# A change to a kernel

A Trainium2 kernel in raw Bass. Each change is traced through the code before it is run; then its result is given, and at the end why.

## The inputs

From the reference program:

~~~python
D_MODEL = 1024
BATCH = 1
SEQ = 256
DEPTH = 2
DN_HEADS = 8
DN_DK = 128
DN_DV = 128
DN_CONV = 4
DN_CHUNK = 64
SB_HEADS = 8
SB_DH = 64
SB_BLOCK = 128
D_FF = 3584
N_EXPERTS = 8
TOP_K = 2
MOE_BLOCK = 128
EPS = 1e-6
N_DENSE = (DEPTH + 1) // 2
N_MOE = DEPTH // 2
N_BRANCH = 2
DN_QK = DN_HEADS * DN_DK
DN_V = DN_HEADS * DN_DV
SB_W = SB_HEADS * SB_DH
_WIDTHS = (2 * DN_QK + DN_V, DN_V, DN_HEADS, DN_HEADS, SB_W, SB_W, SB_W, N_BRANCH * D_MODEL)
IN_COLS = sum(_WIDTHS)
SPLIT_AT = tuple(int(s) for s in np.cumsum(_WIDTHS)[:-1])
N_A_LAYERS = DEPTH // 2
N_B_LAYERS = DEPTH - N_A_LAYERS
D_FF_2 = 2816
RMS_EPS = 1e-6
S5_GROUP_CH = 16
S5_GROUPS = D_MODEL // S5_GROUP_CH
S5_STATE = 64
DT_MIN = 0.001
DT_MAX = 0.1
N_HEADS = 16
HEAD_DIM = D_MODEL // N_HEADS
N_KV_HEADS = 4
Q_PER_KV = N_HEADS // N_KV_HEADS
CMP_LEN = 32
CMP_STRIDE = 16
CMP_HIDDEN = 2 * HEAD_DIM
SEL_LEN = 64
SEL_TOPN = 8
WIN = 512
WIN_QB = 128
SEL_QB = 64
N_BRANCH_2 = 3
ATTN_SCALE = HEAD_DIM ** -0.5
def setup_inputs(seed=0):
    out = dict(first_inputs(seed))
    for name, value in second_inputs(seed + 1).items():
        if name != "x":
            out[name + "_2"] = value
    return out
def setup_inputs(seed=0):
    import zlib
    import numpy as np
    out = dict(_drawn_inputs(seed))
    spreads = {}
    factors = {'dn_out_norm': 4.417,
     'router_b': 4.964,
     'ffn1_norm_2': 4.886,
     'mix_norm_2': 6.028,
     'ffn2_norm_2': 5.365,
     's5_a_re_2': 64.0,
     's5_a_im_2': 2.705,
     's5_log_dt_2': 2.775,
     's5_b_re_2': 3.764,
     's5_b_im_2': 3.806,
     's5_c_re_2': 3.769,
     's5_c_im_2': 3.762,
     'kv_norm_2': 8.0,
     'k_norm_cmp_2': 36.566,
     'k_norm_slc_2': 8.0,
     'k_norm_win_2': 8.0,
     'cmp_pos_k_2': 8.0,
     'q_norm_2': 8.0,
     'cmp_pos_v_2': 8.0}
    for name, (base, spread) in spreads.items():
        noise = np.random.default_rng([zlib.crc32(name.encode()), seed]).standard_normal(out[name].shape)
        drawn = base * np.exp(spread * noise) if base else spread * noise
        out[name] = __import__('jax').numpy.asarray(drawn.astype(out[name].dtype))
    for name, factor in factors.items():
        out[name] = (out[name] * factor).astype(out[name].dtype)
    return out
~~~

## The kernel

This version passes the check below. Parts that the changes do not touch are left out, as marked.

~~~python
from contextlib import ExitStack
import concourse.bass as bass
from concourse import mybir
import numpy as np
F32 = mybir.dt.float32
U32 = mybir.dt.uint32
F32R = mybir.dt.float32r
ALU = mybir.AluOpType
ACT = mybir.ActivationFunctionType
AX = mybir.AxisListType.X
P = 128
TOK = 256
NT = TOK // P
D = 1024
KT = D // P
# ... lines 16 to 24 left out
QH = 16
# ... lines 26 to 28 left out
RING = 6
UNIT = 2048
TWO_PI = 2 * np.pi
def columns(spec):
    at, out = 0, {}
    for name, width in spec:
# ... lines 35 to 38 left out
CC = columns([("ident", 128), ("ones", 128), ("half_ones", 128), ("upper", 128), ("lower_strict", 128),
              ("key_after", 128), ("level0_lower", 128), ("level", 7 * 128), ("stick_mask", 384), ("iota", 8),
              ("cmp_add", NT * NCMP), ("cmp_mul", NT * NCMP), ("onehot", 511)])
PC = columns([("c", 8), ("ada_b", 96), ("norm_mix", 16), ("norm_ffn", 16), ("conv_w", 192), ("dn_out_norm", 2),
# ... lines 43 to 47 left out
LATER = 40
FIRST = 8
UN = columns([("ada0", FIRST), ("w_in0", 30), ("up0", 6), ("w_out0", 4), ("ffn", 3 * BLK1),
# ... lines 51 to 53 left out
NUNITS = UN["width"] + LATER
# ... lines 55 to 61 left out
def program(nc, A):
    ctx = ExitStack()
    with ctx:
        def sb(name, cols, dt=F32):
            return ctx.enter_context(nc.sbuf_tensor(name, [P, cols], dt))
        sems = {}
        def sem(name):
            if name not in sems:
                sems[name] = ctx.enter_context(nc.semaphore(name))
            return sems[name]
# ... lines 72 to 82 left out
        def at(name, count, stage=0, total=None):
            return sem(name), stage * (TOTAL[name] if total is None else total) + count
        with ExitStack() as plain:
            ring = [plain.enter_context(nc.sbuf_tensor(f"ring{r}", [P, UNIT], F32)) for r in range(RING)]
        ring_low = [sb(f"ring_low{r}", UNIT, F32R) for r in range(RING)]
        X = sb("x", KT * TOK)
        CON = sb("constants", CC["width"])
        PAR = sb("parameters", PC["width"])
        WORK = 28160
        HB, FSB, FGB = WORK, WORK + 2048, WORK + 3072
        with nc.sbuf_tensor("before_gathered", [P, 8192], F32), nc.sbuf_tensor("gathered", [P, 8192], F32) as GATHERED:
            pass
        with nc.sbuf_tensor("big", [P, WORK], F32) as BIG, nc.sbuf_tensor("tail", [P, 4096], F32) as TAIL:
            pass
        PARTS = sb("parts", WORK, F32R)
        TAIL_PARTS = sb("tail_parts", 4096, F32R)
        H = TAIL[:, 0:KT * TOK]
        FS = TAIL[:, 2048:3072]
        FG = TAIL[:, 3072:4096]
        RS = sb("inverse_rms", TOK)
        LNB = sb("log_mean_square", TOK)
        EPSB = sb("epsilon", 2)
        MOD = sb("modulation", 96)
        ADA_C = sb("silu_c", 8)
        NSC = sb("norm_scale", 8)
# ... lines 108 to 110 left out
        bank = [PS[:, b * 512:(b + 1) * 512] for b in range(8)]
# ... lines 112 to 117 left out
        def con(name, width=128, extra=0, p0=0, pn=P):
            return CON[p0:p0 + pn, CC[name] + extra:CC[name] + extra + width]
        def par(name, width, extra=0, p0=0, pn=P):
            return PAR[p0:p0 + pn, PC[name] + extra:PC[name] + extra + width]
        ident = con("ident")
        ones = con("ones")
# ... lines 124 to 132 left out
        ZB, VT = CONV + 2048, HB + 1024
        SP = (FSB, CONV + 5120, SBQ, SBQ + 768)
# ... lines 135 to 147 left out
        QB, OB, LG, PT, CPT = 0, 2048, 4096, 10240, HB
# ... lines 149 to 157 left out
        def big(off, width, p0=0, pn=P):
            if off >= WORK:
                return TAIL[p0:p0 + pn, off - WORK:off - WORK + width]
            return BIG[p0:p0 + pn, off:off + width]
        def parts(off, width):
            if off >= WORK:
                return TAIL_PARTS[:, off - WORK:off - WORK + width]
            return PARTS[:, off:off + width]
        def w_high(room, n):
            return room[n % 2]
        def h_high(room):
            return room[2]
        ROOM = ROOM_MIX = (SLOT["E"], SLOT["D"], SLOT["F"])
# ... lines 171 to 176 left out
        SPLITS, SPLIT_BLOCKS = {}, {}
        splits = blocks_before = 0
        for name, count in (("w_in0", 0), ("ffn", BLK1), ("w_in1", 0), ("ffn1_0", BLK2), ("ffn2_0", BLK2), ("ffn1_1", BLK2),
                            ("ffn2_1", BLK2)):
            SPLITS[name], SPLIT_BLOCKS[name] = splits, blocks_before
            splits += 3 * count if count else PROJECTIONS
            blocks_before += count
        INPUTS = {name: i for i, name in enumerate(SPLITS)}
        def unit_role(p):
            return (p % 2, p // 2) if p < 4 else (2, 0) if p == 4 else ((p - 5) % 3, 2 + (p - 5) // 3)
        def turned(area, b):
            return parts(area + b % 2 * 512 + TOK, TOK)
        MOE = UN["moe"]
# ... lines 190 to 198 left out
            return (blocks - 3) // 2
        tab_dram = A["tab"]
        HID = (6 * 512, 7 * 512 + 384)
        MIX_UNITS = 12
# ... lines 203 to 208 stand in the diff
                return s, big(ADA_SLOTS[0][s], UNIT), (n // 2 + 1 if s == 0 else n // 2 + 1 if n < 10 else n - 4)
            m = n - MIX_UNITS
            s = m % 4
            return s, big(ADA_SLOTS[1][s], UNIT), (5, 7, 0, 0)[s] + m // 4 + 1
        def ada_sum(n):
# ... lines 214 to 217 left out
            return (big(27648, TOK), big(27904, TOK), RS[:, :], LNB[:, :], SM[:, 960:960 + TOK], big(FSB, TOK))[n]
# ... lines 219 to 225 left out
            stage_no[who] = stage_no.get(who, 0) + 1
            eng.drain().then_inc(sem("stage_done"), 1)
            eng.wait_ge(sem("stage_done"), 4 * stage_no[who])
        stage = ctx.enter_context(nc.Block())
# ... lines 230 to 242 stand in the diff
                    sp.wait_ge(sem("unit_done"), m * RING + (r + 1 - RING))
                    sp.dma_start(ring[r][:, :], A["wall"][m * RING + (r + LATER)]).then_inc(sem(f"loaded{r}"), 16)
            for n in range(whole * RING, MOE):
                sp.wait_ge(sem("unit_done"), n - RING + 1)
                sp.dma_start(ring[n % RING][:, :], A["wall"][n + LATER]).then_inc(sem(f"loaded{n % RING}"), 16)
            def pair_half(q, i, unit, k_half):
                r = (MOE + q) % RING
                sp.wait_ge(sem("unit_done"), i * 84 + (MOE + q - RING + 1))
                sp.dma_start(view(ring[r], 0, [[1024, 2], [1, 1024]]),
                             A["wall"][bass.ds(i * 84 + (unit + LATER), 2), :, k_half * 1024:(k_half + 1) * 1024]
                             .rearrange("u p c -> p u c")).then_inc(sem(f"loaded{r}"), 16)
            def expert_units(i, e):
                for b in range(BLK1):
# ... lines 256 to 264 left out
                    sp.wait_ge(sem("unit_done"), i * 84 + (MOE + q + 2 - RING + 1))
                    sp.dma_start(ring[r][:, :], A["wall"][i * 84 + (here + w2_at(b) + LATER)]).then_inc(sem(f"loaded{r}"), 16)
            pair_half(0, 0, MOE, 0)
            pair_half(1, 0, MOE, 1)
            with sp.Fori(0, EXPERTS // 2 - 1) as i:
# ... lines 270 to 275 left out
            for n in range(rest, first * RING):
                sp.wait_ge(sem("unit_done"), n - RING + 1)
                sp.dma_start(ring[n % RING][:, :], A["wall"][n + LATER]).then_inc(sem(f"loaded{n % RING}"), 16)
            units = UN["width"]
            whole = units // RING
            with sp.Fori(first, whole) as m:
                for r in range(RING):
                    sp.wait_ge(sem("unit_done"), m * RING + (r + 1 - RING))
                    sp.dma_start(ring[r][:, :], A["wall"][m * RING + (r + LATER)]).then_inc(sem(f"loaded{r}"), 16)
            for n in range(whole * RING, units):
                sp.wait_ge(sem("unit_done"), n - RING + 1)
                sp.dma_start(ring[n % RING][:, :], A["wall"][n + LATER]).then_inc(sem(f"loaded{n % RING}"), 16)
            for b in range(4):
                sp.wait_ge(sem("result"), b + 1)
                sp.dma_start(A["out"][:, b * 512:(b + 1) * 512], X[:, b * 512:(b + 1) * 512]).then_inc(sem("stored"), 16)
            sp.wait_ge(sem("stored"), 64)
        @stage.tensor
        def _(pe):
            def arrived(n, more=0):
                pe.wait_ge(sem(f"loaded{n % RING}"), more * 16 + 16 * (n // RING + 1))
            def tile(n, k):
                return ring[n % RING][:, k * P:(k + 1) * P]
            def cols_unit(n, dst, kt=KT, tiles=2, src=H, rounds=0, width=TOK, src_off=0, normed=None):
                arrived(n, rounds)
                for t in range(tiles):
                    for k in range(kt):
                        if normed is not None and t == 0:
                            pe.wait_ge(*at("normed", k + 1, normed))
                        mm = pe.matmul(dst(t), tile(n, k * tiles + t),
                                       src[:, src_off + k * width:src_off + (k + 1) * width],
                                       start=(k == 0), stop=(k == kt - 1))
                mm.then_inc(sem("unit_done"), 1)
            def half(b, t):
                return bank[b][:, t * TOK:(t + 1) * TOK]
            def norm(i, b):
                for t in range(KT):
                    if t % 2 == 0:
                        pe.wait_ge(*at("norm_sq", t // 2 + 1, SUMMED.index(i)))
                    mm = pe.matmul(half(b, 0), ones, big(SQ0 + t * TOK, TOK), start=(t == 0), stop=(t == KT - 1))
                mm.then_inc(sem("norm_sum"), 1)
            def ada():
                for n in range(FIRST):
# ... lines 318 to 324 stand in the diff
            def ada_later(first, count, o, col):
                pe.wait_ge(sem("ada_weighed"), (first + count) * WEIGH_OPS)
                for n in range(count):
                    for t in range(2):
                        c = col + 2 * n + t
                        mm = pe.matmul(o[:, c:c + 1], ada_sum(first + n)[:, t * P:(t + 1) * P], ones[:, 0:1], start=True, stop=True)
                mm.then_inc(sem("ada_summed"), 1)
            def product(o, high, low, in_high, in_low, start, stop, **kw):
# ... lines 333 to 335 left out
            def cols_split(n, dst, room, first=None):
                for t in range(2):
                    for k in range(KT):
                        if first is not None and t == 0 and k % 2 == 0:
                            pe.wait_ge(*at("h_low", k // 2 + 1, INPUTS[first]))
                        c = (k * 2 + t) * P
                        mm = product(dst(t), parts(w_high(room, n) + c, P), ring_low[n % RING][:, c:c + P],
                                     parts(h_high(room) + k * TOK, TOK), parts(HB + k * TOK, TOK), k == 0, k == KT - 1)
                mm.then_inc(sem("unit_done"), 1)
            def project(l):
                for k in range(KT):
                    pe.wait_ge(*at("normed", k + 1, 2 * l))
                    for n in range(NT):
                        mm = pe.matmul(bank[6][:, n * 16:n * 16 + 16], H[:, k * TOK + n * P:k * TOK + (n + 1) * P],
                                       par("w_ba", 16, l * 128 + k * 16), start=(k == 0 and n == 0), stop=(k == KT - 1),
                                       skip_group_check=True)
                    if k % 2:
                        mm.then_inc(sem("ba"), 1)
                with pe.Fori(0, 3) as i:
                    for u in range(RING):
                        pe.wait_ge(sem("evac"), l * 30 + i * RING + u + 1)
                        pe.wait_ge(sem("w_low"), i * RING + (SPLITS[f"w_in{l}"] + u + 1))
                        cols_split(UN[f"w_in{l}"] + u, lambda t: half(u, t), ROOM_MIX, f"w_in{l}" if u == 0 else None)
                for p in range(18, PROJECTIONS):
                    pe.wait_ge(sem("evac"), l * 30 + p + 1)
                    pe.wait_ge(sem("w_low"), SPLITS[f"w_in{l}"] + p + 1)
                    cols_split(UN[f"w_in{l}"] + p, lambda t: half(p % RING, t), ROOM_MIX)
                    if 20 <= p < 24:
                        qk_sums(l, p - 20)
            def qk_sums(l, j):
                pe.wait_ge(*at("qk_sq", j // 2 + 1, l, 2))
                for c in range(2):
                    if j:
                        pe.wait_ge(*at("qk_log", 2 * j + c - 1, l, 8))
                    pe.matmul(bank[6 + c][:, :], ones, big(SLOT["A"] + (2 * j + c) * 512, 512), start=True, stop=True)\
                        .then_inc(sem("qk_sum"), 1)
            def qkc(which, h, n):
# ... lines 373 to 378 stand in the diff
                for b in range(4):
                    pe.matmul(bank[b][:, :], ones, big(SLOT["A"] + b * 512, 512), start=True, stop=True).then_inc(sem("gr"), 1)
                pe.wait_ge(*at("qk_normed", 2, l, 2))
                pe.wait_ge(*mixer("cum_read", l))
# ... lines 383 to 452 left out
                def o_sum(b):
                    pe.wait_ge(*at("o_sq", b + 1, l, 4))
                    pe.matmul(bank[4 + b][:, :], ones, big(SLOT["E"] + b * 512, 512), start=True, stop=True).then_inc(sem("o_sum"), 1)
# ... lines 456 to 543 left out
            def down(n, par2, first=False, rounds=0):
# ... lines 545 to 550 left out
                mm.then_inc(sem("unit_done"), 1)
            def slots_up(i, q, k_half, block, xh, xl):
# ... lines 553 to 560 left out
                mm.then_inc(sem("unit_done"), 1)
            def slots_down(i, q, block, b, acc):
# ... lines 563 to 572 left out
                mm.then_inc(sem("unit_done"), 1)
# ... lines 574 to 604 left out
            def dense_up(i, q, block):
# ... lines 606 to 613 left out
                mm.then_inc(sem("unit_done"), 2)
# ... lines 615 to 633 left out
            def ffn_split(name, blocks, base, room):
                n, sp0, b0 = UN[name], SPLITS[name], SPLIT_BLOCKS[name]
                def step(p, i=0):
# ... lines 637 to 642 left out
                    pe.wait_ge(sem("w_low"), i * RING + (sp0 + p + 1))
                    if which < 2:
                        if b > 1:
                            pe.wait_ge(sem("gated"), i * 2 + (base + b - 1))
                        cols_split(n + p, lambda t: half(2 * (b % 2) + which, t), room, name if p == 0 else None)
                    else:
                        pe.wait_ge(sem("g_low"), i * 2 + (b0 + b + 1))
                        def out(o, f):
                            c = (f * KT + o) * P
                            g = (b % 2) * 512 + f * TOK
                            return product(half(4 + o // 2, o % 2), parts(w_high(room, n + p) + c, P),
                                           ring_low[r][:, c:c + P], parts(FSB + g, TOK), parts(FGB + g, TOK),
                                           p == 4 and f == 0 and o % 2 == 0, True, skip_group_check=True)
# ... lines 656 to 667 left out
                        mm.then_inc(sem("unit_done"), 1)
                for p in range(5):
                    step(p)
                with pe.Fori(0, loop_rounds(blocks)) as i:
                    for p in range(5, 11):
                        step(p, i)
                for p in range(5 + 6 * loop_rounds(blocks), 3 * blocks):
# ... lines 675 to 684 stand in the diff
                    pe.wait_ge(*at("qk_log", 8, l, 8))
                    ada_later(0, MIX_UNITS, bank[7], 64)
                delta(l)
                combine(l)
                norm(2 * l + 1, 7)
# ... lines 690 to 692 left out
                pe.wait_ge(*at("normed", 8, 3))
                for n in range(NT):
                    for k in range(KT):
                        mm = pe.transpose(bank[4 + 2 * n + k // 4][:, (k % 4) * P:(k % 4 + 1) * P],
                                          H[:, k * TOK + n * P:k * TOK + (n + 1) * P], ident)
                mm.then_inc(sem("hn_ps"), 1)
                for n in range(NT):
                    for k in range(KT):
                        mm = pe.matmul(bank[0][:, n * 8:n * 8 + 8], H[:, k * TOK + n * P:k * TOK + (n + 1) * P],
                                       par("router_w", 8, k * 8), start=(k == 0), stop=(k == KT - 1))
# ... lines 703 to 706 left out
                pe.matmul(bank[5][:, 8:16], ones, SM[:, MASK:MASK + 8], start=True, stop=False)
                pe.matmul(bank[5][:, 8:16], upper, SM[:, MASK + 8:MASK + 16], start=False, stop=True)
                for n in range(NT):
                    pe.matmul(bank[5][:, 16:24], ones, SM[:, MASK + 8 * n:MASK + 8 * n + 8], start=(n == 0), stop=(n == NT - 1))
                pe.matmul(bank[5][:, 128:256], ones, upper, start=True, stop=True).then_inc(sem("places"), 1)
                for half_e in range(2):
                    pe.wait_ge(sem("gate_diag"), half_e + 1)
                    for b in range(2):
                        mm = pe.matmul(bank[1 + 2 * half_e + b][:, :], ones, big(GD + half_e * 1024 + b * 512, 512), start=True, stop=True)
# ... lines 716 to 720 left out
                with pe.Fori(0, EXPERTS // 2) as i:
                    for j in range(2):
                        pe.wait_ge(sem("gather_low"), i * 2 + (j + 1))
                        pe.wait_ge(sem("gather_high"), i * 2 + (j + 1))
                        for k in range(KT):
                            for n in range(NT):
                                mm = pe.matmul(bank[4 + 2 * j + k // 4][:, (k % 4) * P:(k % 4 + 1) * P],
                                               big(HN + n * 1024 + k * P, P), BIG[:, bass.ds(i * 512 + (SEL + j * 256 + n * P), P)],
                                               start=(n == 0), stop=(n == NT - 1))
# ... lines 730 to 752 left out
            pe.wait_ge(*at("normed", 8, 6))
# ... lines 754 to 874 left out
            def weigh_values(i, r, hh):
# ... lines 876 to 881 left out
                pe.matmul(o, big(VN + br * 512 + g * 64, 64), big(pt_at(i, hh), TOK), start=(br == 0 and hh < 2), stop=False,
                          skip_group_check=True)
                mm = pe.matmul(o1, big(VN + br * 512 + 256 + g * 64, 64), big(pt_at(i, hh) + TOK, P), start=False, stop=False,
                               skip_group_check=True)
# ... lines 886 to 924 left out
        def _(ve):
            def lk(ins):
                link(ve, "vector_step", ins)
            def tt(out, a, b, op):
                return ve.tensor_tensor(out, a, b, op)
            def norm_v(i, scale_off, shift, dst=None, split=None, room=ROOM):
                dst = H if dst is None else dst
                def h_low(c):
                    ve.wait_ge(*at("h_high", c + 1, INPUTS[split]))
                    if split[:4] == "w_in":
                        ve.wait_ge(*at("ba", c + 1, i // 2))
                    tt(parts(HB + c * 512, 512), H[:, c * 512:(c + 1) * 512], parts(h_high(room) + c * 512, 512).bitcast(F32),
                       ALU.subtract).then_inc(sem("h_low"), 1)
                if split is not None:
                    w_low(UN[split], SPLITS[split] + 1, room)
                if i in SUMMED:
                    ve.wait_ge(*at("norm_rs", 1, SUMMED.index(i)))
                for t in range(KT):
                    w = NSC[:, t:t + 1] if scale_off is None else par(scale_off[0], 1, scale_off[1] + t)
                    ve.scalar_tensor_tensor(dst[:, t * TOK:(t + 1) * TOK], X[:, t * TOK:(t + 1) * TOK], w, RS[:, :],
                                            ALU.mult, ALU.mult).then_inc(sem("norm_scaled" if shift else "normed"), 1)
                    if split is not None and t % 2 and t > 1:
                        h_low(t // 2 - 1)
                if split is not None:
                    h_low(3)
                    w_low(UN[split] + 1, SPLITS[split] + 2, room)
            def w_low(n, count, room, i=0):
                ve.wait_ge(sem("w_high"), i * RING + count)
                r = n % RING
                tt(ring_low[r][:, :], ring[r][:, :], parts(w_high(room, n), UNIT).bitcast(F32), ALU.subtract)\
                    .then_inc(sem("w_low"), 1)
            def ffn_split_v(name, blocks, base, room, beside=None):
                n, sp0, b0 = UN[name], SPLITS[name], SPLIT_BLOCKS[name]
                def step(p, i=0):
                    which, b = unit_role(p)
                    g = (b % 2) * 512
                    if which == 1:
                        ve.wait_ge(sem("silu"), i * 2 + (base + b + 1))
                        ve.wait_ge(sem("unit_done"), i * RING + (n + p + 1))
# ... lines 964 to 983 left out
            def slots_low(i, q):
                ve.wait_ge(sem("x_high"), i * 84 + (q + 1))
                r = (MOE + q) % RING
                tt(ring_low[r][:, :], ring[r][:, :], parts(slot_at(q), UNIT).bitcast(F32), ALU.subtract).then_inc(sem("x_low"), 1)
# ... lines 988 to 992 left out
            def slots_gate(i, q, block):
                g = block % 2 * 512
                ve.wait_ge(sem("silu"), i * 28 + (BLK1 + block + 1))
                ve.wait_ge(sem("unit_done"), i * 84 + (MOE + q + 1))
                tt(FG[:, g:g + TOK], FS[:, g:g + TOK], bank[block % 2][:, TOK:2 * TOK], ALU.mult).then_inc(sem("gated"), 1)
            def slots_expert_v(i, e):
# ... lines 999 to 1017 left out
                ve.wait_ge(sem("unit_done"), i * 84 + (MOE + last + 1))
# ... lines 1019 to 1032 left out
            def dense_gate(i, q, block):
                g = block % 2 * 512
                ve.wait_ge(sem("silu"), i * 28 + (BLK1 + block + 1))
                ve.wait_ge(sem("unit_done"), i * 84 + (MOE + q + 1))
                tt(FG[:, g:g + 512], FS[:, g:g + 512], bank[2 * (block % 2) + 1][:, :], ALU.mult).then_inc(sem("gated"), 1)
            def dense_expert_v(i, e):
# ... lines 1039 to 1043 left out
                ve.wait_ge(sem("unit_done"), i * 84 + (MOE + last + 1))
# ... lines 1045 to 1061 left out
            a_re, a_im = par("a_re", 32), par("a_im", 32)
# ... lines 1063 to 1072 left out
            lk(ve.tensor_scalar(SM[:, RN:RN + 256], SM[:, RN:RN + 256], magic, None, ALU.subtract))
# ... lines 1074 to 1076 left out
            for part in (p1, p2, p3):
                lk(ve.scalar_tensor_tensor(SM[:, PH:PH + 256], SM[:, RN:RN + 256], -part, SM[:, PH:PH + 256], ALU.mult, ALU.add))
# ... lines 1079 to 1098 left out
            lk(tt(zi, zi, t1, ALU.subtract))
            lk(tt(zi, zi, den, ALU.mult))
            ve.wait_ge(sem("inputs"), 32)
            ve.wait_ge(sem("c_act"), 1)
            def weigh(u, done, rounds):
                ve.wait_ge(sem(f"loaded{u}"), rounds * 16 + 16 * (done // RING + 1))
                if not (isinstance(rounds, int) and done < 2):
                    ve.wait_ge(sem("unit_done"), rounds * RING + (done - 1))
                for k in range(KT):
                    acc = big(ACC + (2 * (u % 2) + k % 2) * TOK, TOK)
                    w = ring[u][:, k * TOK:(k + 1) * TOK]
                    if k < 2:
                        ve.tensor_scalar(acc, w, ADA_C[:, k:k + 1], None, ALU.mult).then_inc(sem("weighted"), 1)
# ... lines 1112 to 1121 stand in the diff
                done = n * WEIGH_OPS
                acc = (ada_sum(n), big(FSB + TOK, TOK) if n < MIX_UNITS else big(ADA_FFN + 28 * TOK, TOK))
                for k in range(KT):
                    if k < 2:
                        if n and k:
# ... lines 1127 to 1135 left out
            def mod_later(times, o, first, width):
                ve.wait_ge(sem("ada_summed"), times)
                lk(tt(MOD[:, first:first + width], o, par("ada_b", width, first), ALU.add))
            FFN_WEIGHS = dict(zip([1, 2, 3, 4, 5, 6] + [p for p in range(7, 39) if (p - 5) % 3 != 1], range(MIX_UNITS, LATER)))
# ... lines 1140 to 1145 stand in the diff
                    ve.wait_ge(*at("bank_out", b + 1, stage))
                else:
                    ve.wait_ge(sem("unit_done"), UN[name] + 3 * blocks)
# ... lines 1149 to 1157 stand in the diff
                lk(ve.reciprocal(SM[:, 0:16], SM[:, 0:16]))
                lk(tt(view(SM, 16, [[8, 2], [1, 8]]), view(bank[6], 8, [[16, 2], [1, 8]]),
                      view(PAR, PC["dt_bias"] + l * 16, [[8, 2], [1, 8]]), ALU.add))
                ve.scalar_tensor_tensor(SM[:, 32:48], SM[:, 16:32], -1.0, SM[:, 16:32], ALU.mult, ALU.max).then_inc(mixer("a_abs", l)[0], 1)
                if l:
                    mod_later(3, bank[7][:, 0:32], 64, 32)
                for p in range(2, 8):
                    w_low(UN[name] + p, SPLITS[name] + p + 1, ROOM_MIX)
# ... lines 1166 to 1186 left out
                for p in range(8, PROJECTIONS):
                    w_low(UN[name] + p, SPLITS[name] + p + 1, ROOM_MIX)
# ... lines 1189 to 1193 left out
                    elif p < 22:
                        x = (p - 20) * 2048
                        ve.wait_ge(*at("conv_silu", p - 19, l, 3))
                        tt(big(SLOT["A"] + x, 2048), big(CONV + x, 2048), big(CONV + x, 2048), ALU.mult).then_inc(sem("qk_sq"), 1)
                    elif p in (23, 24, 28, 29):
                        tap(2, (23, 24, 28, 29).index(p))
                    else:
                        x = (p - 26) * 2048
# ... lines 1202 to 1207 stand in the diff
                    mod_later(1, bank[7][:, 64:88], 16, 24)
                ve.tensor_scalar(RS[:, 0:P], con("upper"), 1.0, 1e30, ALU.subtract, ALU.mult)
                lk(ve.tensor_scalar(RS[:, P:2 * P], con("lower_strict"), 1.0, -1e30, ALU.subtract, ALU.mult))
                def chains(off, count):
# ... lines 1212 to 1217 left out
                for b in range(4):
                    x = b * 512
                    ve.wait_ge(*at("gr", b + 1, l, 4))
                    tt(chains(SLOT["B"] + x, 4), view(bank[b], 0, [[P, 4], [1, P]]), view(SM, 80 + 4 * b, [[1, 4], [0, P]]),
                       ALU.subtract).then_inc(sem("gr_read"), 1)
                    ve.wait_ge(*at("gr_read", b + 1, l, 4))
                    ve.scalar_tensor_tensor(chains(SLOT["C"] + x, 4), chains(SLOT["B"] + x, 4), 0.0, each(RS, P, 4),
                                            ALU.max, ALU.add).then_inc(sem("decay_arg"), 1)
                tt(SM[:, 112:128], SM[:, 96:112], SM[:, 80:96], ALU.subtract).then_inc(mixer("kd_arg", l)[0], 1)
# ... lines 1227 to 1234 left out
                lk(tt(chains(SLOT["E"], 16), chains(SLOT["D"], 16), each(CON, CC["level0_lower"], 16), ALU.mult))
                tt(chains(SLOT["E"], 16), each(CON, CC["ident"], 16), chains(SLOT["E"], 16), ALU.subtract)
                for b in range(4):
                    x = b * 512
                    ve.wait_ge(*at("lt_out", b + 1, l, 4))
                    lk(tt(chains(SLOT["F"] + x, 4), chains(SLOT["C"] + x, 4), each(CON, CC["level"], 4), ALU.mult))
                    tt(chains(SLOT["F"] + x, 4), each(CON, CC["ident"], 4), chains(SLOT["F"] + x, 4), ALU.subtract)\
                        .then_inc(sem("level_init"), 1)
                for s in range(6):
                    for q in range(4):
                        ve.wait_ge(*at("level_p", 4 * s + q + 1, l, 24))
                        x = q * 512
                        if s < 5:
                            tt(big(SLOT["E"] + x, 512), big(SLOT["E"] + x, 512), bank[4 + q % 2][:, :], ALU.subtract)
                        lk(tt(big(SLOT["F"] + x, 512), big(SLOT["F"] + x, 512), bank[6 + q % 2][:, :], ALU.subtract))
                        ve.nop().then_inc(sem("level_t"), 1)
                    if s == 0:
                        ve.scalar_tensor_tensor(chains(SLOT["B"], 16), chains(SLOT["B"], 16), 0.0, each(RS, 0, 16),
                                                ALU.min, ALU.add).then_inc(mixer("u_arg", l)[0], 1)
                    elif s == 1:
                        ve.wait_ge(*mixer("u_exp", l))
                        tt(big(SLOT["B"], 2048), big(SLOT["A"], 2048), big(SLOT["B"], 2048), ALU.mult)
# ... lines 1257 to 1279 left out
                ve.tensor_copy(big(SLOT["A"], 512), bank[0][:, :])
                ve.tensor_copy(big(SLOT["A"] + 512, 512), bank[1][:, :]).then_inc(mixer("vnew0", l)[0], 1)
# ... lines 1282 to 1293 left out
                ve.tensor_copy(big(SLOT["A"] + 1024, 512), bank[4][:, :])
                ve.tensor_copy(big(SLOT["A"] + 1536, 512), bank[5][:, :]).then_inc(mixer("vnew1", l)[0], 1)
# ... lines 1296 to 1313 left out
                for b in range(4):
                    ve.wait_ge(sem("unit_done"), n + b + 1)
                    tt(big(SLOT["D"] + b * 512, 512), bank[b][:, :], big(GATES + b * 512, 512), ALU.mult)
                ve.wait_ge(sem("unit_done"), n + 6)
# ... lines 1318 to 1322 left out
                for t in range(KT):
                    ve.wait_ge(sem("unit_done"), n + t // 2 + 1)
# ... lines 1325 to 1347 left out
                tt(view(SM, 48, [[1, 2]]), view(SM, 17, [[8, 2]]), view(SM, 16, [[8, 2]]), ALU.subtract).then_inc(sem("route_arg"), 1)
# ... lines 1349 to 1413 left out
            def ffn2(name, l, last=False):
                nonlocal norms, done_blocks
                which = name[:4] + "_norm"
                room = ROOM2.get(name, ROOM)
# ... lines 1418 to 1545 left out
            for u in range(6):
                ve.wait_ge(sem("unit_done"), UN["kv"] + u + 1)
# ... lines 1548 to 1603 left out
            def q_scale(u):
# ... lines 1605 to 1610 left out
                ve.scalar_tensor_tensor(q, q, par("q_norm", 1), rs, ALU.mult, ALU.mult).then_inc(sem("q_normed"), 1)
# ... lines 1612 to 1637 left out
            for u in range(4):
                ve.wait_ge(sem("unit_done"), UN["q"] + u + 1)
# ... lines 1640 to 1659 left out
            for i in range(GROUPS):
                if i + 2 < GROUPS:
                    logits_out(i + 2)
                if i == 0:
# ... lines 1664 to 1668 left out
                    for n in range(NT):
                        cn = view(BIG, CP + n * W_, [[NCMP, QH], [1, NCMP]])
                        ins = tt(cn, cn, view(CON, CC["cmp_mul"] + n * NCMP, [[0, QH], [1, NCMP]]), ALU.mult)
# ... lines 1672 to 1679 left out
            for b in range(4):
                ve.wait_ge(sem("unit_done"), UN["w_o"] + b + 1)
                tt(X[:, b * 512:(b + 1) * 512], X[:, b * 512:(b + 1) * 512], bank[b][:, :], ALU.add).then_inc(sem("x_new"), 1)
            ffn2("ffn2_1", 1, last=True)
        @stage.scalar
        def _(se):
            act = se.activation
            def lk(ins):
                link(se, "scalar_step", ins)
            def w_hi(n, room, i=0):
                se.wait_ge(sem(f"loaded{n % RING}"), i * 16 + 16 * (n // RING + 1))
                se.wait_ge(sem("unit_done"), i * RING + (n - 1))
                act(parts(w_high(room, n), UNIT), ring[n % RING][:, :], ACT.Copy).then_inc(sem("w_high"), 1)
            def ffn_split_s(name, blocks, base, room):
                n, b0 = UN[name], SPLIT_BLOCKS[name]
                def step(p, i=0):
                    which, b = unit_role(p)
                    g = (b % 2) * 512
                    if p + 2 < 3 * blocks:
                        w_hi(n + p + 2, room, i)
                    if which == 0:
                        se.wait_ge(sem("unit_done"), i * RING + (n + p + 1))
# ... lines 1702 to 1704 left out
                    if which == 1:
                        se.wait_ge(sem("gated"), i * 2 + (base + b + 1))
                        act(parts(FSB + g, 512), FG[:, g:g + 512], ACT.Copy).then_inc(sem("g_high"), 1)
                for p in range(5):
                    step(p)
                with se.Fori(0, loop_rounds(blocks)) as i:
                    for p in range(5, 11):
                        step(p, i)
# ... lines 1713 to 1719 stand in the diff
                    for c in range(4):
                        if i in UPDATED:
                            se.wait_ge(*at("x_new", c + 1, UPDATED.index(i)))
# ... lines 1723 to 1735 stand in the diff
                        act(H[:, t * TOK:(t + 1) * TOK], H[:, t * TOK:(t + 1) * TOK], ACT.Identity,
                            bias=MOD[:, l * 48 + part * 8 + t:l * 48 + part * 8 + t + 1]).then_inc(sem("normed"), 1)
                    if split is not None and t % 2:
# ... lines 1739 to 1744 stand in the diff
            def slots_high(i, q):
                r = (MOE + q) % RING
                se.wait_ge(sem(f"loaded{r}"), i * (14 * 16) + 16 * ((MOE + q) // RING + 1))
                if q >= 4:
                    se.wait_ge(sem("unit_done"), i * 84 + (MOE + q - 3))
                act(parts(slot_at(q), UNIT), ring[r][:, :], ACT.Copy).then_inc(sem("x_high"), 1)
            def slots_in_high(i, e):
                act(parts(XHL[e % 2][0], 1024), GATHERED[:, bass.ds(i * 2048 + e * 1024, 1024)], ACT.Copy)\
                    .then_inc(sem("xh_high"), 1)
            def expert_silu(i, q, block, width):
                g = block % 2 * 512
                se.wait_ge(sem("unit_done"), i * 84 + (MOE + q + 1))
                se.wait_ge(sem("gated"), i * 28 + (BLK1 + block - 1))
                src = bank[block % 2][:, 0:TOK] if width == TOK else bank[2 * (block % 2)][:, :]
                act(FS[:, g:g + width], src, ACT.Silu).then_inc(sem("silu"), 1)
# ... lines 1760 to 1796 left out
            act(SM[:, 160:192], par("log_dt", 32), ACT.Exp).then_inc(sem("s5_dt"), 1)
# ... lines 1798 to 1802 left out
            act(ADA_C[:, :], par("c", 8), ACT.Silu).then_inc(sem("c_act"), 1)
            se.wait_ge(sem("inputs"), 32)
            se.nop().then_inc(sem("evac"), 6)
            norms = 0
            for l in range(LAYERS):
# ... lines 1808 to 1810 left out
                def evacuate(p, dst):
# ... lines 1812 to 1814 left out
                    se.wait_ge(sem("unit_done"), i * RING + (UN[name] + u + 1))
# ... lines 1816 to 1820 left out
                se.wait_ge(*at("ba", 4, l))
# ... lines 1822 to 1829 left out
                for p in range(12, PROJECTIONS):
# ... lines 1831 to 1835 left out
                    if 20 <= p < 24:
                        for b in (2 * p - 40, 2 * p - 39):
                            se.wait_ge(*at("qk_sum", b + 1, l, 8))
                            act(big(SLOT["A"] + b * 512, 512), bank[6 + b % 2][:, :], ACT.Ln, bias=EPSB[:, 0:1]).then_inc(sem("qk_log"), 1)
                    if p == 22:
                        se.wait_ge(*at("qk_log", 4, l, 8))
                        act(big(SLOT["A"], 2048), big(SLOT["A"], 2048), ACT.Exp, scale=-0.5, bias=EPSB[:, 1:2]).then_inc(sem("qk_rs"), 1)
# ... lines 1843 to 1855 left out
                for b in range(4):
                    se.wait_ge(*at("kk", 5 + b, l, 8))
                    act(big(SLOT["A"] + b * 512, 512), bank[b][:, :], ACT.Copy).then_inc(sem("qk_out"), 1)
# ... lines 1859 to 1876 left out
                def softplus(j):
                    z, sp = big(ZB + j * 768, 768), big(SP[j], 768)
                    lk(act(sp, z, ACT.Abs))
                    lk(act(sp, sp, ACT.Exp, scale=-1.0))
                    act(sp, sp, ACT.Ln, bias=1.0).then_inc(sem("sp_ln"), 1)
# ... lines 1882 to 1934 left out
            def ffn2(name):
                nonlocal norms, done_blocks
                room = ROOM2.get(name, ROOM)
# ... lines 1938 to 1947 left out
            for u in range(4):
                se.wait_ge(sem("unit_done"), UN["glu"] + u + 1)
# ... lines 1950 to 2027 left out
        def _(po):
            def lk(ins):
                link(po, "pool_step", ins)
            po.memset(EPSB[:, 0:1], EPS)
            po.memset(EPSB[:, 1:2], float(-0.5 * np.log(P))).then_inc(sem("eps_set"), 1)
            def ada_load(n):
                s, w, _ = ada_slot(n)
                po.dma_start(w, A["wall"][FIRST + n]).then_inc(sem(f"ada_loaded{s}"), 16)
            for n in range(MIX_UNITS):
                if n < 2:
                    po.wait_ge(sem("unit_done"), FIRST)
# ... lines 2039 to 2041 left out
            for l in range(LAYERS):
                for s in range(6):
                    for q in range(4):
# ... lines 2045 to 2048 left out
                        po.tensor_tensor(view(BIG, LTS + q * 512, [[P, 4], [1, P]]), view(BIG, SLOT["C"] + q * 512, [[P, 4], [1, P]]),
                                         view(CON, CC["level"] + (s + 1) * P, [[0, 4], [1, P]]), ALU.mult).then_inc(sem("level_mask"), 1)
# ... lines 2051 to 2061 left out
            for i, name in enumerate(("b_re", "b_im", "c_re", "c_im")):
                po.dma_start(big(S5RAW + i * 512, 512), A[name]).then_inc(sem("s5_here"), 16)
# ... lines 2064 to 2067 left out
            for i, name in enumerate(("w1_k", "w1_v")):
                po.dma_start(big(W1 + i * 4096, 4096), A[name]).then_inc(sem("w1_here"), 16)
            stage_end(po, "po")
            stage_end(po, "po")
def laid_out(inputs):
# ... lines 2073 to 2085 left out
    wall = np.empty((NUNITS, P, UNIT), np.float32)
    at = 0
# ... lines 2088 to 2130 left out
    par = np.zeros((P, PC["width"]), np.float32)
# ... lines 2132 to 2169 left out
def constants():
    con = np.zeros((P, CC["width"]), np.float32)
# ... lines 2172 to 2197 left out
def build(nc):
    A = {}
    for name, shape in (("wall", (NUNITS, P, UNIT)), ("par", (P, PC["width"])), ("con", (P, CC["width"])), ("x", (P, 2048)),
                        ("b_re", (P, 512)), ("b_im", (P, 512)), ("c_re", (P, 512)), ("c_im", (P, 512)),
                        ("w1_k", (P, 4096)), ("w1_v", (P, 4096))):
        A[name] = nc.dram_tensor(f"in_{name}", shape, F32, kind="ExternalInput").ap()
    A["tab"] = nc.dram_tensor("bias_table", (QH, 384), F32, kind="Internal").ap()
    A["out"] = nc.dram_tensor("out", (P, 2048), F32, kind="ExternalOutput").ap()
# ... lines 2206 to 2215 left out
~~~

## The check

Each version is built for the chip and then run in the instruction-level simulator with its race detector on. The run must end, and the outputs must be finite and agree with the reference within bounds. A version can fail by a data race, a semaphore race, a deadlock, NaN or inf, wrong values, a read of memory that it has not written, or a refusal by the build. The simulator fills memory that was never written with NaN and refuses most reads of bytes that still belong to an earlier tile.

## Change 1, to the kernel above

~~~diff
--- before.py
+++ after.py
@@ -203,6 +203,8 @@
         WEIGH_OPS = 9
         ADA_SLOTS = ((PROJ + 11264, PROJ + 13312), (0, 2048, 4096, 6144))
         ADA_FFN = 8192
+        CON_PARTS = 2 if CC["ones"] else 1
+        ADA_ORDER = (4, 0, 5, 1, 6, 2, 7, 3)
         def ada_slot(n):
             if n < MIX_UNITS:
                 s = 1 if n >= 10 else n % 2
@@ -230,13 +232,18 @@
         @stage.sync
         def _(sp):
             sp.dma_start(PAR[:, :], A["par"]).then_inc(sem("par_here"), 16)
-            sp.dma_start(CON[:, :], A["con"]).then_inc(sem("inputs"), 16)
             sp.dma_start(X[:, :], A["x"]).then_inc(sem("inputs"), 16)
+            c = CC["ones"]
+            sp.dma_start(ones, A["con"][:, c:c + P]).then_inc(sem("inputs"), 16)
             for r in range(RING):
-                sp.dma_start(ring[r][:, :], A["wall"][r]).then_inc(sem(f"loaded{r}"), 16)
+                sp.dma_start(ring[r][:, :], A["wall"][ADA_ORDER[r]]).then_inc(sem(f"loaded{r}"), 16)
             for n in range(RING, 2 * RING):
                 sp.wait_ge(sem("unit_done"), n - RING + 1)
-                sp.dma_start(ring[n % RING][:, :], A["wall"][n if n < FIRST else n + LATER]).then_inc(sem(f"loaded{n % RING}"), 16)
+                sp.dma_start(ring[n % RING][:, :], A["wall"][ADA_ORDER[n] if n < FIRST else n + LATER])\
+                    .then_inc(sem(f"loaded{n % RING}"), 16)
+            if c:
+                sp.dma_start(CON[:, 0:c], A["con"][:, 0:c]).then_inc(sem("con_rest"), 16)
+            sp.dma_start(CON[:, c + P:CC["width"]], A["con"][:, c + P:CC["width"]]).then_inc(sem("con_rest"), 16)
             whole = MOE // RING
             with sp.Fori(2, whole) as m:
                 for r in range(RING):
@@ -318,7 +325,7 @@
                     pe.wait_ge(sem("weighted"), (n + 1) * KT)
                     for t in range(2):
                         for chain in range(2):
-                            mm = pe.matmul(bank[0][:, 2 * n + t:2 * n + t + 1],
+                            mm = pe.matmul(bank[n // 2][:, 2 * (n % 2) + t:2 * (n % 2) + t + 1],
                                            big(ACC + (2 * (n % 2) + chain) * TOK + t * P, P), ones[:, 0:1],
                                            start=(chain == 0), stop=(chain == 1))
                     mm.then_inc(sem("unit_done"), 1)
@@ -373,6 +380,7 @@
                 return big(CONV + (which * HEADS + h) * TOK + n * P, P)
             def delta(l):
                 pe.wait_ge(sem("evac"), l * 30 + 36)
+                pe.wait_ge(sem("con_rest"), CON_PARTS * 16)
                 pe.wait_ge(*mixer("gu", l))
                 pe.matmul(bank[4][:, 0:16], upper, SM[:, 64:80], start=True, stop=True)
                 pe.matmul(bank[4][:, 16:32], ones, SM[:, 64:80], start=True, stop=True).then_inc(mixer("cum", l)[0], 1)
@@ -675,10 +683,11 @@
                     step(p)
             pe.wait_ge(sem("par_here"), 16)
             pe.wait_ge(sem("inputs"), 32)
+            norm(0, 7)
             ada()
             for l in range(LAYERS):
-                norm(2 * l, 0 if l else 7)
                 if l:
+                    norm(2, 0)
                     ada_later(24, 16, bank[7], 0)
                 project(l)
                 if l == 0:
@@ -1112,10 +1121,6 @@
                     else:
                         ve.wait_ge(sem("weighted"), rounds * (RING * KT) + (done * KT + k - 1))
                         ve.scalar_tensor_tensor(acc, w, ADA_C[:, k:k + 1], acc, ALU.mult, ALU.add).then_inc(sem("weighted"), 1)
-            for u in range(FIRST):
-                weigh(u % RING, u, 0)
-            ve.wait_ge(sem("unit_done"), FIRST)
-            lk(ve.tensor_tensor(MOD[:, 0:2 * FIRST], bank[0][:, 0:2 * FIRST], par("ada_b", 2 * FIRST), ALU.add))
             def weigh_later(n):
                 s, w, loads = ada_slot(n)
                 ve.wait_ge(sem(f"ada_loaded{s}"), 16 * loads)
@@ -1140,6 +1145,33 @@
             def weigh_beside(p):
                 if p in FFN_WEIGHS:
                     weigh_later(FFN_WEIGHS[p])
+            def first_norm(name):
+                def h_low(c):
+                    ve.wait_ge(sem("h_high"), c + 1)
+                    ve.wait_ge(sem("ba"), c + 1)
+                    tt(parts(HB + c * 512, 512), H[:, c * 512:(c + 1) * 512],
+                       parts(h_high(ROOM_MIX) + c * 512, 512).bitcast(F32), ALU.subtract).then_inc(sem("h_low"), 1)
+                for u in range(3):
+                    weigh(u, u, 0)
+                ve.wait_ge(sem("norm_rs"), 1)
+                for j in range(4):
+                    ve.wait_ge(sem("unit_done"), 2 * j + 2)
+                    for part in range(2):
+                        c = 8 * (1 - part) + 2 * j
+                        ins = tt(MOD[:, c:c + 2], bank[j][:, 2 * part:2 * part + 2], par("ada_b", 2, c), ALU.add)
+                    lk(ins)
+                    lk(ve.scalar_tensor_tensor(NSC[:, 2 * j:2 * j + 2], MOD[:, 8 + 2 * j:10 + 2 * j], 1.0,
+                                               par("norm_mix", 2, 2 * j), ALU.add, ALU.mult))
+                    for t in (2 * j, 2 * j + 1):
+                        ve.scalar_tensor_tensor(H[:, t * TOK:(t + 1) * TOK], X[:, t * TOK:(t + 1) * TOK], NSC[:, t:t + 1], RS[:, :],
+                                                ALU.mult, ALU.mult).then_inc(sem("norm_scaled"), 1)
+                    for u in range(3 + 2 * j, min(5 + 2 * j, FIRST)):
+                        weigh(u % RING, u, 0)
+                    if j:
+                        h_low(j - 1)
+                w_low(UN[name], SPLITS[name] + 1, ROOM_MIX)
+                h_low(3)
+                w_low(UN[name] + 1, SPLITS[name] + 2, ROOM_MIX)
             norms = 0
             def x_ready(b, name, blocks, stage):
                 if b < 3:
@@ -1149,9 +1181,12 @@
             def mod(l, part, t=0, w=8):
                 return MOD[:, l * 48 + part * 8 + t:l * 48 + part * 8 + t + w]
             for l in range(LAYERS):
-                lk(ve.scalar_tensor_tensor(NSC[:, :], mod(l, 1), 1.0, par("norm_mix", 8, l * 8), ALU.add, ALU.mult))
                 name = f"w_in{l}"
-                norm_v(norms, None, True, split=name, room=ROOM_MIX)
+                if l:
+                    lk(ve.scalar_tensor_tensor(NSC[:, :], mod(l, 1), 1.0, par("norm_mix", 8, l * 8), ALU.add, ALU.mult))
+                    norm_v(norms, None, True, split=name, room=ROOM_MIX)
+                else:
+                    first_norm(name)
                 norms += 1
                 ve.wait_ge(*mixer("beta_exp", l))
                 lk(ve.tensor_scalar(SM[:, 0:16], SM[:, 0:16], 1.0, None, ALU.add))
@@ -1202,6 +1237,7 @@
                         ve.wait_ge(*at("qk_rs", p - 25, l, 2))
                         tt(big(CONV + x, 2048), big(CONV + x, 2048), big(SLOT["A"] + x, 2048), ALU.mult).then_inc(sem("qk_normed"), 1)
                 ve.wait_ge(*at("qk_normed", 2, l, 2))
+                ve.wait_ge(sem("con_rest"), CON_PARTS * 16)
                 tt(view(BIG, SLOT["A"], [[P, 16], [1, P]]), view(CON, CC["upper"], [[0, 16], [1, P]]),
                    view(SM, 64, [[1, 16], [0, P]]), ALU.mult).then_inc(mixer("gu", l)[0], 1)
                 if l == 0:
@@ -1713,7 +1749,7 @@
                 for p in range(5 + 6 * loop_rounds(blocks), 3 * blocks - 1):
                     step(p)
             def norm_s(i, shift=None, split=None, room=ROOM):
-                if split is not None:
+                if split is not None and i:
                     w_hi(UN[split], room)
                 if i in SUMMED:
                     se.preload_act_table_set("natural_log_exp_and_others")
@@ -1723,13 +1759,15 @@
                         elif i == FINAL_NORM + 1:
                             se.wait_ge(*at("normed", 2 * c + 2, FINAL_NORM))
                         act(big(SQ0 + c * 512, 512), X[:, c * 512:(c + 1) * 512], ACT.Square).then_inc(sem("norm_sq"), 1)
-                if split is not None:
+                if split is not None and i:
                     w_hi(UN[split] + 1, room)
                 if i in SUMMED:
                     se.wait_ge(*at("norm_sum", 1, SUMMED.index(i)))
                     lk(act(LNB[:, :], bank[NORM_BANK[i]][:, 0:TOK], ACT.Ln, bias=EPSB[:, 0:1], scale=1 / D))
                     act(RS[:, :], LNB[:, :], ACT.Exp, scale=-0.5).then_inc(sem("norm_rs"), 1)
                 for t in range(KT):
+                    if i == 0 and t == KT - 2:
+                        w_hi(UN[split], room)
                     if shift is not None:
                         l, part = shift
                         se.wait_ge(sem("norm_scaled"), counts["scaled"] + t + 1)
@@ -1739,6 +1777,8 @@
                         c = t // 2
                         se.wait_ge(*at("normed", t + 1, i))
                         act(parts(h_high(room) + c * 512, 512), H[:, c * 512:(c + 1) * 512], ACT.Copy).then_inc(sem("h_high"), 1)
+                if i == 0:
+                    w_hi(UN[split] + 1, room)
                 if shift is not None:
                     counts["scaled"] += KT
             counts = {"scaled": 0}
~~~

### Trace

1. The hunks in order.
- Constants: `CON_PARTS = 2 if CC["ones"] else 1` and `ADA_ORDER = (4, 0, 5, 1, 6, 2, 7, 3)`.
- Sync queue: CON is loaded as `ones` first (`inputs`), the rest after the first 12 ring loads (`con_rest`). Ring loads n < 8 fetch `wall[ADA_ORDER[n]]`.
- PE `ada`: unit n writes `bank[n // 2]` at columns 2*(n%2)+t.
- PE `delta`: new wait on `con_rest`.
- PE main: `norm(0, 7)` moves ahead of `ada()`.
- Vector: the eight `weigh` calls and the MOD add are removed. `first_norm` interleaves weighs, MOD, NSC, H, `h_low` and `w_low`. A `con_rest` wait comes before the `gu` product.
- Scalar `norm_s`: for i == 0, `w_hi(UN[split])` moves to t == 6 and `w_hi(UN[split] + 1)` to after the t loop.

2. Are the counts of `inputs` and `con_rest` right? X gives 16 and `ones` gives 16, so `wait_ge(inputs, 32)` still means both have landed. `CC["ones"]` is 128, since `ident` precedes it, so two DMAs raise `con_rest` to 32, and the waits ask for 2*16 = 32. Two DMAs share that semaphore, but only the full sum is waited for, so an early partial count cannot pass it. The two column ranges 0:128 and 256:width leave out exactly the `ones` columns.

3. Do the permuted units land in the right MOD columns? Ring load 0 is wall unit 4 (MOD columns 8, 9) and goes to bank 0 columns 0:2. Load 1 is wall unit 0 (MOD 0, 1) and goes to bank 0 columns 2:4. The vector reads `c = 8 * (1 - part) + 2 * j`: for j=0, part 0 gives c=8 from columns 0:2 and part 1 gives c=0 from columns 2:4. For j=3, loads 6 and 7 are wall 7 and 3, in bank 3, read as c=14 and c=6. The mapping matches.

4. Can PE write a bank that the vector is reading? Bank j is read after `unit_done` 2*j + 2, when PE's ada units for that bank are complete and the next one writes bank j+1. Later `project` writes bank 0 in `cols_split` only after `w_low` ≥ 1, and that `w_low` is issued after all four bank reads on the vector's FIFO queue. There is no collision in the printed order. `norm(0, 7)` uses bank 7, which is disjoint.

5. Scalar start. It passes `inputs` 32, skips the first `w_hi`, squares X (four `norm_sq`), and waits for `norm_sum`. PE has passed `inputs` 32 and runs `norm(0, 7)`, so `norm_sum` arrives, then Ln and Exp give `norm_rs` = 1. Whether SQ0 overlaps ACC now that the squares run earlier depends on offsets in left-out lines; that is not decided here.

6. Vector start. `weigh(0)`, `weigh(1)`; `weigh(2)` waits `unit_done` ≥ 1. PE after `norm` runs ada n=0 on `weighted` ≥ 8, giving `unit_done` = 1. After `weigh(2)`, `weighted` = 24. `norm_rs` ≥ 1 holds.

7. Trip j=0. It waits `unit_done` ≥ 2, met by units 0 and 1. MOD, NSC and H tiles 0 and 1 are written, then `range(3, min(5, 8))` weighs units 3 and 4, needing `unit_done` ≥ 2 and ≥ 3. `weighted` = 40. `if j` is false, so there is no `h_low`. Scalar adds the bias for tiles 0 and 1 (`normed` = 2) and makes `h_high` = 1. The MOD bias columns 0 and 1 were written before `norm_scaled`.

8. Trip j=1. It waits `unit_done` ≥ 4, met by unit 3. H tiles 2 and 3 are written. `range(5, min(7, 8))` weighs units 5 and 6, so `weighted` = 56. Then `h_low(0)` runs: `ve.wait_ge(sem("h_high"), c + 1)` needs 1, which is met. Next comes `ve.wait_ge(sem("ba"), c + 1)`, which needs `ba` ≥ 1.

9. Who raises `ba`? The printed increment is in `project`: `if k % 2: mm.then_inc(sem("ba"), 1)`, first at k=1. On PE the order is `norm(0, 7)`, `ada()`, then `project(0)`. Inside `ada`, `for n in range(FIRST)` runs n = 0..7, each with `pe.wait_ge(sem("weighted"), (n + 1) * KT)`. At n=7 that is 64.

10. Can `weighted` reach 64 while the vector stands at `h_low(0)`? Weighs issued so far are 0, 1, 2, 3, 4, 5, 6, which is seven units and 56. `weigh(7)` is in trip j=2, `range(7, min(9, 8))`, behind the wait in the vector's own program order. Could another engine raise `weighted`? Both printed increments are in `weigh` on the vector engine. So PE is held at n=7 (64 against 56), `project` is never reached, `ba` stays 0, and the vector is held at `ba` ≥ 1.

11. Might `ba` carry an earlier credit? Scalar's printed pre-credit is of `evac` by 6, with `se.nop().then_inc(sem("evac"), 6)`, not of `ba`. Scalar's own `at("ba", 4, l)` matches exactly four increments from `project` (k = 1, 3, 5, 7), which leaves no room for a credit. In the old order all eight weighs stood before `norm_v`, so the same `ba` wait inside `h_low` found PE already past `ada`. The removed block was what ordered them.

12. The remaining engines. Scalar reaches t=4 and waits `norm_scaled` ≥ 5, which the vector never gives, and its `w_hi` at t == 6 is not reached. Sync passes `unit_done` ≥ 6 (PE finished units 0..6, so 7), issues both `con_rest` DMAs, and then waits in the Fori at m=2, r=0 for `unit_done` ≥ 2*6 + 1 - 6 = 7. That passes, but r=1 needs 8 and stays stuck. No DMA frees the others.

13. Weighing. The scale and shift mapping, bank reuse and the split constant load all close. The cycle of vector (`ba` ≥ 1 before `weigh(7)`) and PE (`weighted` ≥ 64 before `project`) depends on no timing and arises on every schedule, near the kernel's start. The SQ0 and ACC offsets are undecided but rank below it. The forecast is a deadlock.

Verdict before the run: it deadlocks (chance of passing: 3 in 100).

### Result

The version deadlocked.

~~~text
DeadlockException: Deadlock detected!
simulate(): machine quiescent with 49 timeline(s) still parked — deadlock:
  core 0 I-1199: parked on SemWait { wait: SyncWait { sync_type: semaphore, id: 114, ant_name: Some("weighted"), wait_mode: sem_ge_imm, wait_value: Some(64), wait_reg: None }, receive_overhead_ns: 29 }
  core 0 I-16540: parked on SemWait { wait: SyncWait { sync_type: semaphore, id: 116, ant_name: Some("ba"), wait_mode: sem_ge_imm, wait_value: Some(1), wait_reg: None }, receive_overhead_ns: 7 }
[cut]
~~~

## Trying a fix

Steps 9 and 10 found it: I-1199 is the wait for `weighted` at 64, I-16540 the wait for `ba` at 1 in `h_low(0)`. The printed message is cut after these two. `h_low` overwrites H, so its `ba` wait must stay; the repair defers `h_low(0)` until after `weigh(7)`.

~~~diff
--- before.py
+++ after.py
@@ -1168,6 +1168,7 @@
                     for u in range(3 + 2 * j, min(5 + 2 * j, FIRST)):
                         weigh(u % RING, u, 0)
-                    if j:
-                        h_low(j - 1)
+                    if j > 1:
+                        h_low(j - 2)
+                h_low(2)
                 w_low(UN[name], SPLITS[name] + 1, ROOM_MIX)
                 h_low(3)
~~~

Trip 2 issues `weigh(7)` and brings `weighted` to 64 before `h_low(0)`. PE then leaves `ada` and raises `ba` to 1 with `normed` at 2. Trip 3 runs `h_low(1)`; parts 2 and 3 follow once all H tiles are scaled, so each part still runs once, in order. The remaining risk is a hidden race: squares and `h_high` now run while ACC is live, at offsets in left-out lines. Early users of CON in left-out lines are a smaller risk. Chance of passing: 82 in 100.

The patched version passed the check.

The run confirms the order: with `weigh(7)` issued before `h_low(0)`, the cycle is gone. It is a cure, and the `ba` waits stay. Parts 0 and 1 of `h_low` come one trip later, and part 2 follows the loop directly; the rest of the change stands. The forecast's risks from ACC offsets and early users of CON were guesses at left-out lines; the check reported no fault there. The patched version was not run on a chip.

## Why change 1 failed

The rule comes from the code: each engine meets its waits in its own program order, so a wait may not stand before a step that the awaited engine needs first. Before the change, the removed loop put all eight `weigh` calls ahead of `norm_v`, and so ahead of every `h_low`. A chip would hang too (not run): the Trainium skill's page on debugging hangs lists unsatisfiable semaphore waits as a cause, and no timing frees these.

The trace in hindsight. The forecast was right, with the right cause. Step 10 decided it by counting the seven weighs against what PE needs, and step 9 supplied the other half by placing the only printed `ba` increment in `project`.
Step 5 left open whether SQ0 overlaps ACC, since the offsets are not printed. The patched version leaves `norm(0, 7)` ahead of `ada()` and the squares early, and it passes the simulator's race detector, so no race showed there. The runs showed no second fault.

To carry over. When one engine's work is interleaved into a formerly sequential phase, check for each wait moved ahead of remaining producer steps whether its increment sits, directly or through further engines, behind a wait for those same steps.
